# A change to a kernel

A Trainium2 kernel in Tile. Each change is traced through the code before it is run; then its result is given, and at the end why.

## The inputs

From the reference program:

~~~python
D_MODEL = 1024
BATCH = 1
SEQ = 1024
DEPTH = 1
MIX_WIDTH = D_MODEL
GDN_WIDTH = MIX_WIDTH // 2
GDN_HEAD_DIM = 64
GDN_HEADS = GDN_WIDTH // GDN_HEAD_DIM
GDN_CHUNK = 64
CONV_K = 5
SGU_WIDTH = MIX_WIDTH - GDN_WIDTH
SGU_GROUPS = 4
SGU_GROUP_DIM = SGU_WIDTH // SGU_GROUPS
SGU_CHUNK = 128
FF_DIM = 4 * D_MODEL
EPS = 1e-6
SPLIT_SIZES = (GDN_WIDTH, GDN_WIDTH, GDN_WIDTH, GDN_WIDTH,
               GDN_HEADS, GDN_HEADS, GDN_HEADS, GDN_HEADS,
               SGU_WIDTH, SGU_WIDTH)
SPLIT_POINTS = tuple(int(s) for s in np.cumsum(SPLIT_SIZES)[:-1])
IN_COLS = sum(SPLIT_SIZES)
kernel_name = "hybrid_gdn_sgu_encoder_block"
_first_inputs = setup_inputs
_narrow_inputs = setup_inputs
~~~

The reference program's inputs, by name, type and shape:

~~~text
x: float32 [1, 1024, 1024]
norm_mix: float32 [1, 1024]
w_in: float32 [1, 1024, 3104]
conv_w: float32 [1, 5, 1536]
a_log_fwd: float32 [1, 8]
dt_bias_fwd: float32 [1, 8]
a_log_bwd: float32 [1, 8]
dt_bias_bwd: float32 [1, 8]
gdn_norm: float32 [1, 64]
sgu_v_norm: float32 [1, 4, 128]
sgu_w: float32 [1, 4, 128, 128]
sgu_b: float32 [1, 4, 128]
sgu_out_norm: float32 [1, 4, 128]
w_out: float32 [1, 1024, 1024]
norm_ffn: float32 [1, 1024]
w_ff1: float32 [1, 1024, 4096]
w_ff2: float32 [1, 4096, 1024]
norm_final: float32 [1024]
~~~

## The kernel

This version passes the check below. Parts that the changes do not touch are left out, as marked.

~~~python
import math
from contextlib import ExitStack
import numpy as np
import concourse.bass as bass
import concourse.tile as tile
from concourse import mybir
from concourse._compat import with_exitstack
F32 = mybir.dt.float32
F32R = mybir.dt.float32r
I32 = mybir.dt.int32
AF = mybir.ActivationFunctionType
ALU = mybir.AluOpType
AX = mybir.AxisListType
PSUM = bass.MemoryType.PSUM
DRAM = bass.MemoryType.DRAM
P = 128
S = 1024
D = 1024
NT = D // P
NB = S // P
NH = 8
DH = 64
# ... lines 23 to 29 stand in the diff
    def head(self):
        while self.q:
            gen, at = self.q[0]
            if self.cost is None:
                self.ready = max(self.ready, at)
                self.cost = next(gen, None)
            while callable(self.cost) and self.cost():
                self.cost = next(gen, None)
            if self.cost is not None:
                break
            self.q.pop(0)
        return self.cost
class Kern:
    AHEAD = 4.0
    def __init__(self, tc, ctx, a, out):
# ... lines 45 to 51 stand in the diff
        w, end = cost.split(), ready
        for e, c in zip(w[::2], w[1::2]):
            if e == "lat":
                end = ready = ready + float(c)
                continue
            self.t[e] = max(self.t[e], ready) + float(c)
            end = max(end, self.t[e] + 0.2)
            if chain or e == "pe":
                ready = self.t[e] + 0.2
        return end
    def step(self, lane, chain=True):
        self.end = lane.ready = self.tick(lane.cost, lane.ready, chain)
        gen = lane.q[0][0]
        lane.cost = next(gen, None)
# ... lines 66 to 72 left out
    def run(self, *main, until=lambda: False):
        m = Lane()
        m.q = [(g, 0.0) for g in main]
        while not until():
            if main and m.head() is None:
                return
            lanes = [l for l in self.lanes.values() if isinstance(l.head(), str)]
            go = next((l for l in lanes if self.start(l) <= self.t["pe"]), None)
            if go is None and isinstance(m.cost, str):
                m.ready = self.t["pe"]
                self.step(m, False)
                continue
            if go is None:
                if not lanes:
                    assert not main and not any(l.q for l in self.lanes.values())
                    return
                go = min(lanes, key=self.start)
                self.t["pe"] = max(self.t["pe"], self.start(go))
            self.step(go)
    def idle(self, *lanes):
# ... lines 93 to 101 stand in the diff
        nc.gpsimd.tensor_tensor(out, in_, self.mhalf.broadcast_to(list(out.shape)), ALU.pow)
    def mm3(self, ps, lh, ll, rh, rl, start, stop):
        mm = self.nc.tensor.matmul
# ... lines 105 to 129 stand in the diff
        self.convw = sm[:, 8:68].rearrange("p (c t) -> p c t", t=5)
        self.sgub = sm[:, 68:72]
        self.nffn = sm[:, 72:80]
        self.ogain = sm[:, 80:84]
        self.gdng = sm[:, 84:85]
        self.mhalf = cp.tile([P, 1], F32, name="mhalf")
        nc.vector.memset(self.mhalf, -0.5)
        gr = cp.tile([P, 2, 16], F32, name="gater")
        nc.sync.dma_start(gr, a["gatep"].partition_broadcast(P))
        self.alog, self.dtb = gr[:, 0], gr[:, 1]
        self.cg = cp.tile([P, 2, NPAIR, NB, 2], F32, name="cg")
        self.eg = cp.tile([P, 2, NPAIR, NB, 2], F32, name="eg")
        self.kd = cp.tile([P, 2, NPAIR, NB, 2], F32, name="kd")
# ... lines 143 to 157 stand in the diff
        tb = slice(b * P, (b + 1) * P)
        for dt in dts:
# ... lines 160 to 216 stand in the diff
                f(*args)
        w = load(*items[0])
        for it, (kind, p, j) in enumerate(items):
            nxt = None
            if kind == "q":
                n = p * 3 + j - 2
                yield lambda: n < 0 or n in self.taps
                for h in range(2):
                    yield "pe 5.2 dve .6" + (" act 1 pool 2.3" if h else "")
                    if h == 0:
                        x = self.cvp.tile([P, S + 4], F32, tag="cx", name="cx", bufs=2)
                        nc.gpsimd.memset(x[:, 0:2], 0.0)
                        nc.gpsimd.memset(x[:, S + 2:S + 4], 0.0)
                    else:
                        nxt = load(*items[it + 1])
                    ps = self.psd()
                    th = slice(h * 512, h * 512 + 512)
                    for dt in range(NT):
                        self.mm3(ps, w[:, 0, dt], w[:, 1, dt], self.xh[dt][:, th], self.xl[dt][:, th],
                                 dt == 0, dt == NT - 1)
                    late.append((self.evac_qkv, ps, x, h, p, j))
# ... lines 238 to 254 stand in the diff
    def evac_qkv(self, ps, x, h, p, j):
        self.nc.vector.tensor_tensor(x[:, 2 + h * 512:514 + h * 512], ps, self.rrow[:, h * 512:h * 512 + 512],
                                     ALU.mult)
        if h == 1:
            self.side(f"conv{(p * 3 + j) % 2}", self.conv(p, j, x))
    def evac_sgu(self, ps, uv, i, g, h):
        b = h * 4 + i
# ... lines 262 to 281 stand in the diff
        nc.vector.tensor_tensor(s2, s, s, ALU.mult)
        nc.vector.tensor_scalar(e, s2, 1.0 / 17, 1.0 / 15, ALU.mult, ALU.add)
        nc.vector.tensor_tensor(e, e, s2, ALU.mult)
        for k in (13, 11, 9, 7, 5, 3):
            nc.vector.scalar_tensor_tensor(e, e, 1.0 / k, s2, ALU.add, ALU.mult)
# ... lines 287 to 329 stand in the diff
        acc = self.cvp.tile([P, S], F32, tag="ca", name="ca", bufs=2)
        cw = self.convw[:, p * 3 + j]
        nc.scalar.activation(acc, x[:, 0:S], AF.Copy, scale=cw[:, 0:1])
        for t in range(1, 5):
            yield "dve 1.2"
            nc.vector.scalar_tensor_tensor(acc, x[:, t:t + S], cw[:, t:t + 1], acc, ALU.mult, ALU.add)
        self.taps.add(p * 3 + j)
        yield "act 1.6"
        nc.scalar.activation(acc, acc, AF.Silu)
        if j < 2:
            n = self.cvp.tile([P, 2, 16], F32, tag="nrm", name="nrm", bufs=2)
# ... lines 341 to 347 stand in the diff
            tv = tok[:, h * 4:h * 4 + 4].rearrange("p b c -> p (b c)")
            nc.scalar.copy(tv, pt)
            if j < 2:
                nc.scalar.activation(pt, tv, AF.Square)
                nc.vector.tensor_reduce(n[:, 0, h * 8:h * 8 + 8], pt.rearrange("p (k d) -> p k d", d=DH), AX.X, ALU.add)
        if j < 2:
            yield "pool 3.3"
            self.rsqrt(n[:, 1], n[:, 0], mul=DH ** -0.5 if j == 0 else 1.0)
            yield "dve 1.1"
            tv = tok.rearrange("p b (t d) -> p (b t) d", d=DH)
            nc.vector.tensor_tensor(tv, tv, n[:, 1].unsqueeze(2).broadcast_to([P, 16, DH]), ALU.mult)
        nc.sync.dma_start(self.tok_d[p, j], tok.rearrange("p b c -> p (b c)"))
        for h in range(2 if j < 2 else 0):
            if h == 0:
# ... lines 362 to 368 stand in the diff
            nc.scalar.copy(self.cm[:, j, h * 512:h * 512 + 512], pt)
        self.ready[p] += 1
# ... lines 371 to 399 stand in the diff
            for w in (0, 1):
                yield "pe 1.4 dve 1.2"
                ps = self.psg()
                for b in range(NB):
                    for c in range(2):
                        ch = slice(b * P + c * 64, b * P + c * 64 + 64)
                        kq = cm[hh * 64:hh * 64 + 64]
                        nc.tensor.matmul(ps[c * 64:c * 64 + 64, b * 64:b * 64 + 64], kq[:, 1, ch], kq[:, w, ch],
                                         start=True, stop=True)
                pv = ps.rearrange("p (b i) -> p b i", i=64)
                for r in range(2):
                    dst = (n5 if w else A5)[:, r, :, hh]
                    nc.vector.tensor_tensor(dst, pv, n5[:, 0, :, hh] if r == w == 0 else dst, ALU.mult)
        self.gram += 1
        nc.sync.dma_start(self.a_d[p], A.rearrange("p u i -> p (u i)"))
        X = tkp.tile([P, 32, 32], F32, tag="lane", name="lane")
        for q in range(4):
            yield "dve 1.2"
# ... lines 418 to 423 stand in the diff
        nc.vector.tensor_copy(bu, self.beta[:, :, p].rearrange("p r b t -> p r (b t)"))
        nc.vector.transpose(bl, bu.rearrange("p r u -> p (r u)"))
        nc.vector.scalar_tensor_tensor(X, X, -1.0, bl.unsqueeze(1).broadcast_to([P, 32, 32]), ALU.mult, ALU.mult)
# ... lines 427 to 433 stand in the diff
            nc.vector.tensor_tensor(X[:, k + 1:32, 0:k], X[:, k + 1:32, 0:k], tv, ALU.add)
        yield "dve 2.6"
        nc.vector.memset(X.rearrange("p c r -> p (c r)")[:, 0:1024:33], 1.0)
        nc.vector.tensor_tensor(X, X, bl.unsqueeze(2).broadcast_to([P, 32, 32]), ALU.mult)
        V = tkp.tile([P, U, 32], F32, tag="V", name="V")
        VT = tkp.tile([P, U, 32], F32, tag="VT", name="VT")
        nc.vector.transpose(V.rearrange("p u c -> p c u"), X)
        yield "dve 1.2"
        nc.vector.transpose(VT.rearrange("p u r -> p r u"), X.rearrange("p c r -> p r c"))
        yt = tkp.tile([P, U, 32], F32, tag="lane", name="yt")
        for g in range(2):
            yield "pe 1.2 act 1"
            py = self.psg()
# ... lines 447 to 453 stand in the diff
                               py[q * 32:q * 32 + 32])
        yield "pe 2 act 2"
        T = self.tbd
        ph = self.psg()
        for q in (1, 3):
            qs = slice(q * 32, q * 32 + 32)
            q0 = slice(q * 32 - 32, q * 32)
            for u in range(16):
                nc.tensor.matmul(ph[q0, u * 32:u * 32 + 32], yt[qs, u], V[qs, u], start=True, stop=True)
                nc.tensor.matmul(ph[qs, u * 32:u * 32 + 32], V[qs, 16 + u], yt[qs, 16 + u], start=True, stop=True)
            for s_, r, o in ((q0, 0, 32), (qs, 1, 0)):
                nc.scalar.mul(T[s_, r * 16:r * 16 + 16, o:o + 32], ph[s_].rearrange("p (u j) -> p u j", j=32), -1.0)
        for q in range(4):
            yield "act 1.1"
            qs = slice(q * 32, q * 32 + 32)
            o = 32 * (q % 2)
# ... lines 470 to 483 stand in the diff
        u, v = uv[:, :, 0:P], uv[:, :, P:2 * P]
        n4 = [P, 4, P]
        def scaled(x):
            yield "act .5 dve .6"
            sq = self.psg().rearrange("p (b c) -> p b c", c=P)
            nc.scalar.activation(sq, x, AF.Square)
            n = sp.tile([P, 2, 4], F32, tag="sn", name="sn", bufs=2)
            nc.vector.tensor_reduce(n[:, 0], sq, AX.X, ALU.add)
            yield "pool 1.2"
            self.rsqrt(n[:, 1], n[:, 0], 1.0 / P)
            nc.gpsimd.tensor_tensor(x, x, n[:, 1].unsqueeze(2).broadcast_to(n4), ALU.mult)
# ... lines 495 to 511 left out
    def groups(self, p):
        for i, b in enumerate((0, 7, 1, 6, 2, 5, 3, 4)):
            self.side(f"g{(p * NB + i) % 3}", self.group(p, b))
    def state(self, p):
        if p not in self.st:
            sp = self.scanp
            self.st[p] = dict(MT=sp.tile([P, NB, 2, P], F32, tag="MT", name="MT"),
                              Pst=sp.tile([P, NB, 2, 2, DH], F32, tag="Pst", name="Pst"),
                              QT=sp.tile([P, NB, 2, P], F32, tag="QT", name="QT"),
                              oacc=sp.tile([P, NB, P], F32, tag="oacc", name="oacc"), done=set())
# ... lines 522 to 528 stand in the diff
        self.gi += 1
        qk = gp.tile([P, 2, 2, DH], F32, tag="qk", name="qk", bufs=3)
        vke = gp.tile([P, 2, 3, DH], F32, tag="vke", name="vke", bufs=3)
        tv = self.tok_d[p].rearrange("j p (b c) -> p j b c", c=P)
        nc.sync.dma_start(qk.rearrange("p j t d -> p j (t d)"), tv[:, 0:2, b])
        nc.sync.dma_start(vke[:, :, 0], tv[:, 2, b].rearrange("p (t d) -> p t d", d=DH))
        for src, dst in ((self.t_d, Tr), (self.a_d, Ar)):
            td = src[p].rearrange("p (r b t i) -> p r b t i", r=2, b=NB, t=2)
            for c in range(2):
                h = slice(c * 64, c * 64 + 64)
# ... lines 539 to 564 left out
        for l, ps in ((Kr, pp), (Ar, pa)):
# ... lines 566 to 589 left out
    def scan(self, p):
        nc = self.nc
        NC = 2 * NB
        ready = lambda b: lambda: p in self.st and {b, NB - 1 - b} <= self.st[p]["done"]
        yield ready(0)
        yield "dve .4"
        sp, st = self.scanp, self.st[p]
        s = sp.tile([P, NC, 2, DH], F32, tag="S", name="S", bufs=1)
# ... lines 598 to 630 left out
    def norm(self, p, oa):
        nc, sp = self.nc, self.scanp
        yield "act .5 dve .6 act .5 dve .6"
        z = sp.tile([P, NB, P], F32, tag="zp", name="zp", bufs=1)
# ... lines 635 to 641 left out
        self.rsqrt(n[:, 1], n[:, 0], 1.0 / DH)
        yield "dve 2.2"
        ok = oa.rearrange("p b (t d) -> p (b t) d", d=DH)
        nc.vector.tensor_tensor(ok, ok, n[:, 1].unsqueeze(2).broadcast_to([P, 16, DH]), ALU.mult)
        nc.vector.tensor_tensor(oa, oa, z, ALU.mult)
        yield from self.to_cm(oa, self.gdng, "A", p)
        self.normed.add(p)
    def to_cm(self, t, gain, *key):
        nc = self.nc
        yield lambda: self.mixes > 0
        for h in range(2):
# ... lines 653 to 659 stand in the diff
                nc.tensor.transpose(pt[:, i * P:i * P + P], t[:, h * 4 + i], self.ident)
            nc.scalar.activation(m[:, 0, hs], pt, AF.Copy, scale=gain)
            nc.vector.scalar_tensor_tensor(m[:, 1, hs], pt, gain, m[:, 0, hs].bitcast(F32), ALU.mult, ALU.subtract)
        self.done.add(key)
    def mix_b(self, g, after=()):
# ... lines 665 to 680 stand in the diff
        for it, (keys, h) in enumerate(todo):
            hs = slice(h * 512, h * 512 + 512)
            yield lambda: all(k in self.done for k in keys)
            mix = [self.mix[k] for k in keys]
            for b in range(NB):
                yield "pe 1.28 dve .6" + (" act 1 dve 1.2" if b == 3 else "")
                if b == 3 and it + 1 < len(todo):
                    nxt = load(*todo[it + 1])
                tb = slice(b * P, (b + 1) * P)
                ps = self.psd()
# ... lines 691 to 697 left out
    def phase3(self):
        nc, a, x1 = self.nc, self.a, self.x1
        with ExitStack() as ctx:
            xp = self.pool("xf", 1, ctx, reuse_waits="tile")
            wp = self.pool("wf", 1, ctx, reuse_waits="tile")
            ps = self.pool("ps3", 1, ctx, space=PSUM)
            ps1 = lambda: ps.tile([P, 512], F32, tag="f1", name="psf1", bufs=4)
            ps2 = lambda: ps.tile([P, 512], F32, tag="f2", name="psf2", bufs=4)
            ss = xp.tile([P, 2, NB], F32, name="ss2")
# ... lines 707 to 714 left out
            xh = [xp.tile([P, S], F32R, name=f"fh{dt}") for dt in range(NT)]
            xl = [xp.tile([P, S], F32R, name=f"fl{dt}") for dt in range(NT)]
            for h in range(2):
                hs = slice(h * 512, h * 512 + 512)
                for dt in range(NT):
                    pt = ps1()
                    for i in range(4):
                        nc.tensor.transpose(pt[:, i * P:i * P + P], x1[h * 4 + i][:, dt * P:(dt + 1) * P], self.ident)
                    g = self.nffn[:, dt:dt + 1]
                    nc.scalar.activation(xh[dt][:, hs], pt, AF.Copy, scale=g)
                    nc.vector.scalar_tensor_tensor(xl[dt][:, hs], pt, g, xh[dt][:, hs].bitcast(F32), ALU.mult,
                                                   ALU.subtract)
            CH = 4
            for c in range(NF // CH):
# ... lines 729 to 735 stand in the diff
                        pf = ps1()
                        for dt in range(NT):
                            ds = slice(dt * P, (dt + 1) * P)
                            self.mm3(pf, w[:, 0, ds], w[:, 1, ds], xh[dt][:, hs], xl[dt][:, hs], dt == 0, dt == NT - 1)
                        r = wp.tile([P, 512], F32, tag="relu", name="relu", bufs=2)
                        nc.scalar.activation(r, pf, AF.Relu)
                        nc.vector.tensor_tensor(r, r, r, ALU.mult)
                        nc.scalar.copy(f[:, 0, hs], r)
                        nc.vector.tensor_tensor(f[:, 1, hs], r, f[:, 0, hs].bitcast(F32), ALU.subtract)
# ... lines 745 to 751 stand in the diff
                        for i in range(CH):
                            self.mm3(pf, ff[i][:, 0, tb], ff[i][:, 1, tb], w2[i][:, 0], w2[i][:, 1], i == 0, i == CH - 1)
                        nc.vector.scalar_tensor_tensor(x1[b][:, ns], pf, r4[:, b:b + 1], x1[b][:, ns], ALU.mult,
                                                       ALU.add)
            nf = wp.tile([P, D], F32, tag="nf", name="nf", bufs=1)
            nc.sync.dma_start(nf, a["nfin"].partition_broadcast(P))
            fs = xp.tile([P, 2, NB], F32, name="fs")
            for b in range(NB):
                nc.scalar.activation(scr(), x1[b], AF.Square, accum_out=fs[:, 0, b:b + 1])
                self.rsqrt(fs[:, 1, b:b + 1], fs[:, 0, b:b + 1], 1.0 / D)
                nc.vector.scalar_tensor_tensor(x1[b], x1[b], fs[:, 1, b:b + 1], nf, ALU.mult, ALU.mult)
                nc.sync.dma_start(self.out[b], x1[b])
    def scratch(self):
        dp = self.pool("scratch", 1, space=DRAM)
        self.z_d = dp.tile([NB, P, 512], F32, name="z_d")
        self.rs_d = dp.tile([S], F32, name="rs_d")
        self.row_d = dp.tile([2, 3, 64, 64], F32, name="row_d")
        self.tok_d = dp.tile([NPAIR, 3, P, NB * P], F32, name="tok_d")
        self.a_d = dp.tile([NPAIR, P, 32 * 64], F32, name="a_d")
        self.t_d = dp.tile([NPAIR, P, 32 * 64], F32, name="t_d")
        self.sg_d = dp.tile([NB, P, 4, P], F32, name="sg_d")
    def build(self):
# ... lines 774 to 800 stand in the diff
        self.st, self.mix, self.mixes, self.done, self.normed = {}, {}, 0, set(), set()
        self.groupp = gp = self.pool("groupp", 2, right, **R)
        self.scanp = self.pool("scanp", 2, right, **R)
        self.ring, self.gi = [], 0
        for nm, k in (("Tr", 3), ("Ar", 3), ("Kr", 3)):
            self.ring.append([gp.tile([P, 2, 2, P], F32, name=f"{nm}{i}", bufs=1) for i in range(k)])
        for i in range(3):
            for x in self.ring:
                nc.gpsimd.memset(x[i], 0.0)
# ... lines 810 to 825 stand in the diff
        right.close()
        left.close()
        pctx.close()
        self.phase3()
# ... lines 830 to 832 left out
def constants():
    i = np.arange(P)
    same = (i[:, None] // 64) == (i[None, :] // 64)
    f = np.float32
    j, k = i[:, None] % 64, np.arange(64)[None, :]
    pre = (same & (i[:, None] <= i[None, :])).astype(f)
# ... lines 839 to 857 stand in the diff
    r["ws"] = c(np.stack([dtile(np.concatenate([su[:, g * P:(g + 1) * P], sv[:, g * P:(g + 1) * P]], 1), 2)
                          for g in range(4)]))
    cw = A["conv_w"][0].reshape(5, 3, NPAIR, P).transpose(3, 2, 1, 0).reshape(P, 60)
    og = A["sgu_out_norm"][0].T
    r["small"] = c(np.concatenate([
        A["norm_mix"][0].reshape(NT, P).T, cw, A["sgu_b"][0].T, A["norm_ffn"][0].reshape(NT, P).T, og,
        np.tile(A["gdn_norm"][0], 2)[:, None]], 1))
    r["gatep"] = c(np.stack([np.concatenate([A["a_log_fwd"][0], A["a_log_bwd"][0]]),
                             np.concatenate([A["dt_bias_fwd"][0], A["dt_bias_bwd"][0]])]))
    r["sgug"] = c(A["sgu_v_norm"][0].reshape(-1))
    r["sguw"] = c(A["sgu_w"][0].transpose(2, 0, 1))
# ... lines 869 to 886 left out
~~~

## The check

Each version is built for the chip and then run in the instruction-level simulator with its race detector on. The run must end, and the outputs must be finite and agree with the reference within bounds. A version can fail by a data race, a semaphore race, a deadlock, NaN or inf, wrong values, a read of memory that it has not written, or a refusal by the build. The simulator fills memory that was never written with NaN and refuses most reads of bytes that still belong to an earlier tile. Tile gives a tile its slot at its first write; tiles of one tag take their slots in the order in which the code first writes them, while other ready work may be reordered; a deadlock over slots is found when the kernel is built. The race detector takes semaphore waits and drains, with what follows from them, as order. Queue order serves between TensorE's matmuls and transposes, except in the row-tile case below; on another engine it does not order a compute instruction's write after an earlier compute instruction's read, whatever the distance. It also counts as data races, when nothing orders them, two engines on one PSUM bank and 32-partition quadrant, reads included; two matmuls from different row tiles of one tiling mode into one bank and quadrant; and two Pool instructions in which different Q7 cores both read or both write the same 16 partitions, the cores being counted from each operand's start partition. A wait on an engine's compute instruction covers its earlier compute instructions. Most reads of SBUF or PSUM bytes last written under another tensor's name are refused, padding included.

## Change 1, to the kernel above

~~~diff
--- before.py
+++ after.py
@@ -23,7 +23,6 @@
 NPAIR = NH // 2
 NF = 32
 EPS = 1e-6
-DBG = {}
 class Lane:
     def __init__(self):
         self.q, self.cost, self.ready = [], None, 0.0
@@ -45,7 +44,7 @@
         self.tc, self.nc, self.ctx, self.a, self.out = tc, tc.nc, ctx, a, out
         self.t = dict(pe=0.0, dve=0.0, act=0.0, pool=0.0)
         self.end = 0.0
-        self.lanes = {k: Lane() for k in ("scan", "norm", "chunk", "conv0", "conv1", "g0", "g1", "g2", "sgu", "mix")}
+        self.lanes = {k: Lane() for k in ("scan", "norm", "gate", "chunk", "prep", "conv0", "conv1", "g0", "g1", "g2", "sgu", "mix")}
     def side(self, lane, *gens):
         self.lanes[lane].q += [(g, self.end) for g in gens]
     def tick(self, cost, ready, chain=True):
@@ -93,9 +92,6 @@
         return lambda: not any(self.lanes[k].head() for k in lanes)
     def pool(self, name, bufs=1, ctx=None, **kw):
         return (ctx or self.ctx).enter_context(self.tc.tile_pool(name=name, bufs=bufs, **kw))
-    def dbg(self, name, ap):
-        if name in DBG:
-            self.nc.sync.dma_start(DBG[name], ap)
     def rsqrt(self, out, in_, scale=1.0, mul=1.0):
         nc = self.nc
         nc.gpsimd.tensor_scalar(in_, in_, scale / mul ** 2, EPS / mul ** 2, ALU.mult, ALU.add)
@@ -105,25 +101,24 @@
         mm(ps, lh, rh, start=start, stop=False)
         mm(ps, lh, rl, start=False, stop=False)
         mm(ps, ll, rh, start=False, stop=stop)
-    def load_w(self, src, shape, raw_pool, w_pool, tag="w"):
+    def load_w(self, src, raw, w, lo):
         nc = self.nc
-        raw = raw_pool.tile([P] + shape, F32, tag="raw", name="raw", bufs=2)
         nc.sync.dma_start(raw, src)
-        w = w_pool.tile([P, 2] + shape, F32R, tag=tag, name="w", bufs={"w": 3, "wo": 4, "w1": 2, "w2": 5, "sguw": 1}[tag])
         nc.scalar.copy(w[:, 0], raw)
-        lo = nc.gpsimd if tag in ("w", "sguw") else nc.vector
         lo.tensor_tensor(w[:, 1], raw, w[:, 0].bitcast(F32), ALU.subtract)
         return w
+    def load_in(self, src, shape):
+        raw = self.rawp.tile([P] + shape, F32, tag="raw", name="raw")
+        w = self.wp.tile([P, 2] + shape, F32R, tag="w", name="w")
+        return self.load_w(src, raw, w, self.nc.gpsimd)
     def consts(self):
         nc, a = self.nc, self.a
         cp = self.cp = self.pool("const")
-        c = cp.tile([P, 128 * 5 + 64 * 3], F32, name="cst")
+        c = cp.tile([P, 128 + 64 * 3], F32, name="cst")
         nc.sync.dma_start(c, a["cst"])
         self.ident = c[:, 0:128]
-        self.tri = [c[:, 128:256], c[:, 256:384]]
-        self.half = [c[:, 384:512], c[:, 512:640]]
-        self.mask_a = c[:, 640:768].rearrange("p (r i) -> p r i", i=64)
-        self.i64 = c[:, 768:832]
+        self.mask_a = c[:, 128:256].rearrange("p (r i) -> p r i", i=64)
+        self.i64 = c[:, 256:320]
         sm = cp.tile([P, 8 + 60 + 4 + 8 + 4 + 1], F32, name="smallc")
         nc.sync.dma_start(sm, a["small"])
         self.nmix = sm[:, 0:8]
@@ -143,15 +138,18 @@
         self.gl = cp.tile([P, NPAIR, NB, 2, 2], F32, name="gl")
         self.beta = cp.tile([P, 2, NPAIR, NB, 2], F32, name="beta")
         self.rstd = cp.tile([P, NB], F32, name="rstd")
-    def load_x(self, dt, xp, rawp):
+    def load_x(self, dt, xp):
         nc = self.nc
-        raw = rawp.tile([P, S], F32, tag="raw", name="xraw")
-        nc.sync.dma_start(raw, self.a["xT"][dt])
+        raw = self.rawp.tile([P, S], F32, tag="raw", name="xraw")
         h = xp.tile([P, S], F32R, name=f"xh{dt}")
         l = xp.tile([P, S], F32R, name=f"xl{dt}")
         g = self.nmix[:, dt:dt + 1]
-        nc.scalar.activation(h, raw, AF.Copy, scale=g)
-        nc.vector.scalar_tensor_tensor(l, raw, g, h.bitcast(F32), ALU.mult, ALU.subtract)
+        k = 2 if dt == 0 else 1
+        for i in range(k):
+            s = slice(i * S // k, (i + 1) * S // k)
+            nc.sync.dma_start(raw[:, s], self.a["xT"][dt][:, s])
+            nc.scalar.activation(h[:, s], raw[:, s], AF.Copy, scale=g)
+            nc.vector.scalar_tensor_tensor(l[:, s], raw[:, s], g, h[:, s].bitcast(F32), ALU.mult, ALU.subtract)
         self.xh.append(h)
         self.xl.append(l)
     def tok_mm(self, ps, b, w, dts):
@@ -160,57 +158,54 @@
             wd = w[dt // 4]
             self.mm3(ps, self.xh[dt][:, tb], self.xl[dt][:, tb], wd[:, 0, dt % 4], wd[:, 1, dt % 4],
                      dt == 0, dt == NT - 1)
-    def z_gates(self, xp, gp, zp):
-        nc, a, rawp, wp = self.nc, self.a, self.rawp, self.wp
-        gt = zp.tile([P, NB, 32], F32, name="gt")
+    def first(self, xp):
+        nc, a = self.nc, self.a
+        N = 288
+        tmp = self.tkp.tile([P, 1024], F32, tag="V", name="tmp")
+        sml = self.tkp.tile([P, 1024], F32, tag="VT", name="sml")
+        ss = sml[:, 0:NB]
         acc = [self.psd() for _ in range(3)] + [self.psg() for _ in range(5)]
-        w1 = []
-        for dt in range(NT):
-            if dt % 4 == 0:
-                w1.append(self.load_w(a["wz"][1, dt // 4], [4, 272], rawp, wp))
-            self.load_x(dt, xp, rawp)
-            for b in range(NB):
-                self.tok_mm(acc[b][:, :272], b, w1, [dt])
-        w0 = [self.load_w(a["wz"][0, h], [4, 272], rawp, wp) for h in range(2)]
-        zraw = zp.tile([P, 2, NB, 272], F32, name="zraw")
-        for b in range(NB):
-            (nc.vector.tensor_copy if b % 2 else nc.scalar.copy)(zraw[:, 1, b], acc[b][:, :272])
-        ss = zp.tile([P, NB], F32, name="ss")
-        for b in range(NB):
-            xr = rawp.tile([P, D], F32, tag="raw", name="xtok")
+        w = []
+        def sumsq(b):
+            xr = self.rawp.tile([P, D], F32, tag="raw", name="xtok")
             nc.sync.dma_start(xr, a["x"][b])
             nc.scalar.activation(xr, xr, AF.Square, accum_out=ss[:, b:b + 1])
+        for dt in range(NT):
+            if dt in (0, 2, 5):
+                k = 2 if dt == 0 else 3
+                t = self.load_in(a["wz1"][:, dt:dt + k], [k, N])
+                w += [t[:, :, i] for i in range(k)]
+            self.load_x(dt, xp)
+            if dt >= 2:
+                sumsq(dt - 2)
+            for b in range(NB):
+                tb = slice(b * P, (b + 1) * P)
+                self.mm3(acc[b][:, :N], self.xh[dt][:, tb], self.xl[dt][:, tb], w[dt][:, 0], w[dt][:, 1],
+                         dt == 0, dt == NT - 1)
+        sumsq(6)
+        sumsq(7)
+        self.rsqrt(self.rstd, ss, 1.0 / D)
+        gt = tmp[:, 0:256].rearrange("p (b c) -> p b c", b=NB)
         for b in range(NB):
-            pz = self.psd()
-            self.tok_mm(pz[:, :272], b, w0, range(NT))
-            nc.vector.tensor_copy(zraw[:, 0, b], pz[:, :272])
-        self.rsqrt(self.rstd, ss, 1.0 / D)
-        rst = self.psg()
-        nc.tensor.transpose(rst[:NB, :P], self.rstd, self.ident)
-        rsr = zp.tile([NB, P], F32, name="rsr")
-        nc.vector.tensor_copy(rsr, rst[:NB, :P])
-        nc.sync.dma_start(self.rs_d.rearrange("(b t) -> b t", t=P), rsr)
-        self.rrow = gp.tile([P, S], F32, name="rrow")
-        nc.sync.dma_start(self.rrow, self.rs_d.partition_broadcast(P))
-        nc.vector.tensor_tensor(gt, zraw[:, 1, :, 240:272], self.rstd.unsqueeze(2).broadcast_to([P, NB, 32]), ALU.mult)
-        for b in range(NB):
-            zt = zp.tile([P, 512], F32, tag="zt", name="zt", bufs=2)
-            nc.scalar.activation(zt[:, 0:272], zraw[:, 0, b], AF.Silu, scale=self.rstd[:, b:b + 1])
-            nc.scalar.activation(zt[:, 272:512], zraw[:, 1, b, :240], AF.Silu, scale=self.rstd[:, b:b + 1])
-            nc.sync.dma_start(self.z_d[b], zt)
-        self.gates(gt, zp)
+            nc.vector.tensor_scalar(gt[:, b], acc[b][:, 256:288], self.rstd[:, b:b + 1], None, ALU.mult)
+            self.evac_z(acc[b], b, 1)
+        return gt, tmp, sml
+    def evac_z(self, ps, b, h):
+        nc = self.nc
+        z = self.sgup.tile([P, 256], F32, tag="zt", name="zt")
+        nc.scalar.activation(z, ps[:, 0:256], AF.Silu, scale=self.rstd[:, b:b + 1])
+        nc.sync.dma_start(self.z_d[b, :, h * 256:h * 256 + 256], z)
     def project(self):
         nc = self.nc
         late, self.taps, self.uv = [], set(), 2
-        cms = {}
         qkv = lambda p: [("q", p, j) for j in range(3)]
         items = []
         for p in range(NPAIR):
-            items += qkv(p) + [("s", p, 0)]
+            items += qkv(p) + [("z", 0, 0)] * (p == 0) + [("s", p, 0)]
         def load(kind, p, j):
             if kind == "q":
-                return self.load_w(self.a["wqkv"][p * 3 + j], [NT, P], self.rawp, self.wp)
-            return [self.load_w(self.a["ws"][p, h], [4, 256], self.rawp, self.wp) for h in range(2)]
+                return self.load_in(self.a["wqkv"][p * 3 + j], [NT, P])
+            return [self.load_in(self.a["ws"][p, h] if kind == "s" else self.a["wz0"][h], [4, 256]) for h in range(2)]
         def flush(n):
             while len(late) > n:
                 f, *args = late.pop(0)
@@ -238,17 +233,18 @@
                     flush(1)
             else:
                 for h in range(2):
-                    yield lambda: self.uv > 0
+                    if kind == "s":
+                        yield lambda: self.uv > 0
                     for i in range(4):
                         yield "pe 2.6 act .4" + (" act 1 pool 2.3" if h and i == 1 else "")
-                        if i == 0:
+                        if i == 0 and kind == "s":
                             self.uv -= 1
                             uv = self.sgup.tile([P, 4, 256], F32, tag="uv", name="uv", bufs=2)
                         if h and i == 1 and it + 1 < len(items):
                             nxt = load(*items[it + 1])
                         ps = self.psd()
                         self.tok_mm(ps[:, :256], h * 4 + i, w, range(NT))
-                        late.append((self.evac_sgu, ps, uv, i, p, h))
+                        late.append((self.evac_sgu, ps, uv, i, p, h) if kind == "s" else (self.evac_z, ps, h * 4 + i, 0))
                         flush(1)
             w = nxt
         flush(0)
@@ -262,20 +258,31 @@
         self.nc.scalar.activation(uv[:, i], ps[:, :256], AF.Gelu, scale=self.rstd[:, b:b + 1])
         if i == 3:
             self.side("sgu", self.sgu(g, h, uv))
-    def gates(self, gt, gp):
+    def gates(self, gt, tmp, sml):
         nc = self.nc
         n = [P, NB, 16]
+        sums = self.tkp.tile([P, 4, P], F32, tag="lane", name="sums")
+        nc.sync.dma_start(sums, self.a["sums"])
+        carve = lambda i: tmp[:, 256 + i * 128:384 + i * 128]
+        e, t, s, s2 = (carve(i).rearrange("p (b c) -> p b c", b=NB) for i in range(4))
+        yield "pe .2 dve .2 lat 4"
+        rst = self.psg()
+        nc.tensor.transpose(rst[:NB, :P], self.rstd, self.ident)
+        rsr = sml[:NB, 128:256]
+        nc.vector.tensor_copy(rsr, rst[:NB, :P])
+        nc.sync.dma_start(self.rs_d.rearrange("(b t) -> b t", t=P), rsr)
+        nc.sync.dma_start(self.rrow, self.rs_d.partition_broadcast(P))
+        yield "act 4"
         ba = self.beta
-        e = gp.tile(n, F32, name="ge")
         for r in range(2):
             nc.scalar.activation(ba[:, r].rearrange("p q b t -> p b q t"),
                                  gt[:, :, r * 8:r * 8 + 8].rearrange("p b (q t) -> p b q t", t=2), AF.Sigmoid)
-        t = gp.tile(n, F32, name="gtt")
+        ea = sml[:, 8:24]
+        nc.scalar.activation(ea, self.alog, AF.Exp)
         nc.vector.tensor_tensor(t, gt[:, :, 16:32], self.dtb.unsqueeze(1).broadcast_to(n), ALU.add)
         nc.scalar.activation(e, t, AF.Abs)
         nc.scalar.activation(e, e, AF.Exp, scale=-1.0)
-        s = gp.tile(n, F32, name="gs")
-        s2 = gp.tile(n, F32, name="gs2")
+        yield "dve 5"
         nc.vector.tensor_scalar(s2, e, 2.0, None, ALU.add)
         nc.vector.reciprocal(s, s2)
         nc.vector.tensor_tensor(s, s, e, ALU.mult)
@@ -287,43 +294,44 @@
         nc.vector.scalar_tensor_tensor(e, e, 1.0, s, ALU.add, ALU.mult)
         nc.vector.tensor_scalar(t, t, 0.0, None, ALU.max)
         nc.vector.scalar_tensor_tensor(t, e, 2.0, t, ALU.mult, ALU.add)
-        ea = gp.tile([P, 16], F32, name="ea")
-        nc.scalar.activation(ea, self.alog, AF.Exp)
         nc.vector.scalar_tensor_tensor(t, t, -1.0, ea.unsqueeze(1).broadcast_to(n), ALU.mult, ALU.mult)
+        yield "pe .6 dve .3"
         pc = self.psg()
         for r in range(2):
             g = t[:, :, r * 8:r * 8 + 8].rearrange("p b (q t) -> p q b t", t=2)
-            nc.tensor.matmul(pc[:, r * 64:r * 64 + 64], self.tri[r], g, start=True, stop=True)
+            nc.tensor.matmul(pc[:, r * 64:r * 64 + 64], sums[:, r], g, start=True, stop=True)
         for r in range(2):
             g = t[:, :, r * 8:r * 8 + 8].rearrange("p b (q t) -> p q b t", t=2)
             for c in range(2):
-                nc.tensor.matmul(pc[:, 128 + (r * 2 + c) * 64:192 + (r * 2 + c) * 64], self.half[c], g,
+                nc.tensor.matmul(pc[:, 128 + (r * 2 + c) * 64:192 + (r * 2 + c) * 64], sums[:, 2 + c], g,
                                  start=True, stop=True)
         v = lambda x: x.rearrange("p r q b t -> p r (q b t)")
         w = pc[:, 0:128].rearrange("p (r k) -> p r k", r=2)
         nc.vector.tensor_copy(v(self.cg), w)
-        nc.scalar.activation(v(self.eg), v(self.cg), AF.Exp)
         tot = pc[:, 128:384].rearrange("p (r c k) -> p r c k", r=2, c=2)
         for c in range(2):
             h = slice(c * 64, c * 64 + 64)
             nc.vector.tensor_tensor(v(self.kd)[h], tot[h, :, c], v(self.cg)[h], ALU.subtract)
-        nc.scalar.activation(v(self.kd), v(self.kd), AF.Exp)
         for r in range(2):
             h = slice(r * 64, r * 64 + 64)
             nc.scalar.activation(self.gl[h].rearrange("p q b t c -> p (q b t) c"),
                                  tot[h, r].rearrange("p c k -> p k c"), AF.Exp)
+        yield "pe .1 dve .4 lat 2"
         pt = self.psg()
         nc.tensor.transpose(pt[:, :P], self.cg.rearrange("p r q b t -> p (r q b t)"), self.ident)
-        row = gp.tile([P, 2, 64], F32, name="cgrow")
+        row = tmp[:, 768:896].rearrange("p (c i) -> p c i", c=2)
         nc.vector.tensor_copy(row, pt[:, :P].rearrange("p (c i) -> p c i", c=2))
-        neg = gp.tile([P, 2, 64], F32, name="cgneg")
+        neg = tmp[:, 896:1024].rearrange("p (c i) -> p c i", c=2)
         nc.vector.tensor_scalar(neg[64:128], row[64:128], -1.0, None, ALU.mult)
+        for c in range(2):
+            for k, src in enumerate((row[0:64], neg[64:128], row[64:128])):
+                nc.sync.dma_start(self.row_d[c, k], src[:, c])
         self.ncg = self.cp.tile([P, 2, NPAIR, NB, 2], F32, name="ncg")
         nc.vector.tensor_copy(self.ncg[:, 0], self.cg[:, 0])
         nc.vector.tensor_scalar(self.ncg[:, 1], self.cg[:, 1], -1.0, None, ALU.mult)
-        for c in range(2):
-            for k, src in enumerate((row[0:64], neg[64:128], row[64:128])):
-                nc.sync.dma_start(self.row_d[c, k], src[:, c])
+        nc.scalar.activation(v(self.eg), v(self.cg), AF.Exp)
+        nc.scalar.activation(v(self.kd), v(self.kd), AF.Exp)
+        self.side("prep", *(self.prep(p) for p in range(NPAIR)))
     def conv(self, p, j, x):
         nc = self.nc
         yield "act 1.1"
@@ -341,7 +349,7 @@
         for h in range(2):
             yield "pe .5 act .5" + (" act .5 dve .6" if j < 2 else "")
             if h == 0:
-                tok = self.tkp.tile([P, NB, P], F32, tag="tok", name="tok", bufs=2)
+                tok = self.tkx.tile([P, NB, P], F32, tag="tok", name="tok", bufs=2)
             pt = self.psg()
             for b in range(4):
                 nc.tensor.transpose(pt[:, b * P:(b + 1) * P], acc[:, (h * 4 + b) * P:(h * 4 + b + 1) * P], self.ident)
@@ -362,7 +370,7 @@
                 yield lambda: self.gram == p
             yield "pe .5 act .5"
             if self.cmp != p:
-                self.cmp, self.cm = p, self.tkp.tile([P, 2, S], F32, tag="cm", name="cm")
+                self.cmp, self.cm = p, self.tkx.tile([P, 2, S], F32, tag="cm", name="cm")
             pt = self.psg()
             for b in range(4):
                 nc.tensor.transpose(pt[:, b * P:(b + 1) * P], tok[:, h * 4 + b], self.ident)
@@ -371,29 +379,39 @@
         if self.ready[p] == 3:
             self.side("chunk", self.stage1(p, self.cm))
     def prep(self, p):
-        nc, tkp = self.nc, self.tkp
-        n = tkp.tile([P, 32, 64], F32, tag="n", name="n")
-        A = tkp.tile([P, 32, 64], F32, tag="A", name="A")
-        ps = slice(p * 16, p * 16 + 16)
-        for c in range(2):
-            h = slice(c * 64, c * 64 + 64)
-            rd = self.row_d[c, :, ps].rearrange("r k i -> r (k i)")
-            nc.sync.dma_start(n[h].rearrange("p (r u) i -> p r (u i)", r=2), rd[0:2].partition_broadcast(64))
-            nc.sync.dma_start(A[h, 16:32].rearrange("p u i -> p (u i)"), rd[2].partition_broadcast(64))
+        nc, tkp = self.nc, self.tkx
         b16 = lambda x: x.rearrange("p b t -> p (b t)").unsqueeze(2).broadcast_to([P, 16, 64])
-        bm = lambda m: m.unsqueeze(1).broadcast_to([P, 16, 64])
-        for v, part, m in ((n[:, 0:16], self.ncg[:, 0, p], 0), (n[:, 16:32], self.ncg[:, 1, p], 0),
-                           (A[:, 16:32], self.cg[:, 1, p], 1)):
+        rows = slice(p * 16, p * 16 + 16)
+        def load(v, k):
+            for c in range(2):
+                nc.sync.dma_start(v[c * 64:c * 64 + 64].rearrange("p u i -> p (u i)"),
+                                  self.row_d[c, k, rows].rearrange("k i -> (k i)").partition_broadcast(64))
+        def decay(v, part, m):
             nc.gpsimd.tensor_tensor(v, v, b16(part), ALU.subtract)
             nc.scalar.activation(v, v, AF.Abs)
             nc.scalar.activation(v, v, AF.Exp, scale=-1.0)
-            nc.gpsimd.tensor_tensor(v, v, bm(self.mask_a[:, m]), ALU.mult)
-        self.nA = n, A
+            nc.gpsimd.tensor_tensor(v, v, self.mask_a[:, m].unsqueeze(1).broadcast_to([P, 16, 64]), ALU.mult)
+        yield lambda: self.gram >= p
+        yield "lat 4"
+        A = tkp.tile([P, 32, 64], F32, tag="A", name="A")
+        load(A[:, 16:32], 2)
+        yield "pool 1.9 act 2 pool 2.3"
+        decay(A[:, 16:32], self.cg[:, 1, p], 1)
+        yield lambda: self.nfree >= p
+        yield "lat 3"
+        n = tkp.tile([P, 32, 64], F32, tag="n", name="n")
+        for r in range(2):
+            load(n[:, r * 16:r * 16 + 16], r)
+        for r in range(2):
+            yield "pool 1.9 act 2 pool 2.3"
+            decay(n[:, r * 16:r * 16 + 16], self.ncg[:, r, p], 0)
+        self.nA[p] = n, A
     def stage1(self, p, cm):
         nc, tkp = self.nc, self.tkp
         U = 32
+        yield lambda: p in self.nA
         yield "lat .1"
-        n, A = self.nA
+        n, A = self.nA[p]
         n5 = n.rearrange("p (r b t) i -> p r b t i", r=2, b=NB)
         A5 = A.rearrange("p (r b t) i -> p r b t i", r=2, b=NB)
         for hh in range(2):
@@ -418,6 +436,10 @@
             qs = slice(q * 32, q * 32 + 32)
             o = 32 * (q % 2)
             nc.vector.transpose(X[qs], n[qs, :, o:o + 32].rearrange("p u j -> p j u"))
+        yield "act 1"
+        nod = tkp.tile([P, U, 32], F32, tag="nod", name="nod")
+        nc.scalar.copy(nod, n[:, :, 32:64])
+        self.nfree += 1
         yield "dve 2"
         bl = tkp.tile([P, 32], F32, tag="bl", name="bl")
         bu = tkp.tile([P, 2, 16], F32, tag="bu", name="bu")
@@ -427,7 +449,7 @@
         for k in range(30, 0, -1):
             yield "dve .8"
             m = 31 - k
-            t = tkp.tile([P, 240], F32, tag="lt", name="lt", bufs=2)
+            t = tkp.tile([P, 240], F32, tag="lt", name="lt")
             tv = t[:, :m * k].rearrange("p (c r) -> p c r", r=k)
             nc.vector.tensor_tensor(tv, X[:, k:k + 1, 0:k].broadcast_to([P, m, k]),
                                     X[:, k + 1:32, k:k + 1].broadcast_to([P, m, k]), ALU.mult)
@@ -447,7 +469,7 @@
             for u in range(16):
                 for q in (0, 2):
                     nc.tensor.matmul(py[q * 32 + 32:q * 32 + 64, u * 32:u * 32 + 32],
-                                     n[q * 32:q * 32 + 32, g * 16 + u, 32:64], VT[q * 32:q * 32 + 32, g * 16 + u],
+                                     nod[q * 32:q * 32 + 32, g * 16 + u], VT[q * 32:q * 32 + 32, g * 16 + u],
                                      start=True, stop=True)
             for q in (1, 3):
                 nc.scalar.copy(yt[q * 32:q * 32 + 32, g * 16:g * 16 + 16].rearrange("p u r -> p (u r)"),
@@ -470,14 +492,13 @@
             nc.scalar.copy(T[qs, 0:16, o:o + 32], V[qs, 0:16])
             nc.scalar.copy(T[qs, 16:32, o:o + 32], VT[qs, 16:32])
         nc.sync.dma_start(self.t_d[p], T.rearrange("p u i -> p (u i)"))
-        if p + 1 < NPAIR:
-            yield "pool 12"
-            self.prep(p + 1)
+        self.solved.add(p)
     def sgu_init(self):
         nc, sp = self.nc, self.sgup
         self.sgv = sp.tile([P, 512], F32, name="sgv")
         nc.sync.dma_start(self.sgv, self.a["sgug"].partition_broadcast(P))
-        self.sgw = self.load_w(self.a["sguw"], [4, P], self.rawp, sp, tag="sguw")
+        raw = self.rawp.tile([P, 4, P], F32, tag="raw", name="raw")
+        self.sgw = self.load_w(self.a["sguw"], raw, sp.tile([P, 2, 4, P], F32R, name="sgw"), nc.gpsimd)
     def sgu(self, g, h, uv):
         nc, sp = self.nc, self.sgup
         gv, ws = self.sgv, self.sgw
@@ -522,7 +543,7 @@
         return self.st[p]
     def group(self, p, b):
         nc, gp = self.nc, self.groupp
-        yield lambda: p < 2 or p - 2 in self.normed
+        yield lambda: p in self.solved and (p < 2 or p - 2 in self.normed)
         yield "lat 4"
         st = self.state(p)
         Tr, Ar, Kr = (x[self.gi % len(x)] for x in self.ring)
@@ -653,7 +674,7 @@
             yield "pe .5 act .5 dve .7"
             if h == 0:
                 self.mixes -= 1
-                m = self.mix[key] = self.outp.tile([P, 2, S], F32R, tag="mix", name="mix", bufs=4)
+                m = self.mix[key] = self.mixp.tile([P, 2, S], F32R, tag="mix", name="mix", bufs=4)
             pt = self.psg()
             hs = slice(h * 512, h * 512 + 512)
             for i in range(4):
@@ -665,16 +686,27 @@
         yield lambda: all(k in self.mix for k in after)
         yield lambda: self.mixes > 0
         yield "lat 4"
-        t = self.outp.tile([P, NB, P], F32, tag="tmp", name="sgt", bufs=2)
+        t = self.mixp.tile([P, NB, P], F32, tag="tmp", name="sgt", bufs=2)
         self.nc.sync.dma_start(t, self.sg_d[:, :, g].rearrange("b t c -> t b c"))
         yield from self.to_cm(t, self.ogain[:, g:g + 1], "B", g)
     def outproj(self, *rounds):
-        nc, op = self.nc, self.outp
+        nc, tkx, tkp = self.nc, self.tkx, self.tkp
+        yield self.idle("conv0", "conv1", "chunk")
+        yield "lat .1"
+        t = [tkx.tile([P, 2, D], F32, tag=k, name="x1") for k in ("cm", "n", "A")]
+        self.x1 = [t[b // 2][:, b % 2] for b in range(6)] + [tkx.tile([P, D], F32, tag="tok", name="x1", bufs=2) for _ in range(2)]
+        for b in range(NB):
+            nc.sync.dma_start(self.x1[b], self.a["x"][b])
+        raw = tkp.tile([P, 4, 512], F32, tag="tbd", name="raw")
+        count = [0]
         def load(keys, h):
             ws = []
             for k, i in keys:
+                c = count[0] % 4
+                count[0] += 1
+                w = tkp.tile([P, 2, 512], F32R, tag=("V", "VT", "lane", "nod")[c], name="wo")
                 src = self.a["wo"][i + (4 if k == "B" else 0)][:, h * 512:h * 512 + 512]
-                ws.append(self.load_w(src, [512], op, op, tag="wo"))
+                ws.append(self.load_w(src, raw[:, c], w, nc.vector))
             return ws
         todo = [(keys, h) for keys in rounds for h in range(2)]
         w = load(*todo[0])
@@ -729,7 +761,8 @@
                 ff = []
                 for i in range(CH):
                     ft = c * CH + i
-                    w = self.load_w(a["w1"][ft].rearrange("p t f -> p (t f)"), [D], wp, wp, tag="w1")
+                    w = self.load_w(a["w1"][ft].rearrange("p t f -> p (t f)"), wp.tile([P, D], F32, tag="raw", name="raw", bufs=2),
+                                    wp.tile([P, 2, D], F32R, tag="w1", name="w1", bufs=2), nc.vector)
                     f = wp.tile([P, 2, S], F32R, tag="ff", name="ff", bufs=5)
                     for h in range(2):
                         hs = slice(h * 512, h * 512 + 512)
@@ -745,7 +778,9 @@
                     ff.append(f)
                 for n in range(2):
                     ns = slice(n * 512, n * 512 + 512)
-                    w2 = [self.load_w(a["w2"][c * CH + i][:, ns], [512], wp, wp, tag="w2") for i in range(CH)]
+                    w2 = [self.load_w(a["w2"][c * CH + i][:, ns], wp.tile([P, 512], F32, tag="raw", name="raw", bufs=2),
+                                      wp.tile([P, 2, 512], F32R, tag="w2", name="w2", bufs=5), nc.vector)
+                          for i in range(CH)]
                     for b in range(NB):
                         tb = slice(b * P, (b + 1) * P)
                         pf = ps2()
@@ -774,27 +809,26 @@
         nc, a = self.nc, self.a
         self.scratch()
         self.consts()
-        pctx, left, right, zctx = ExitStack(), ExitStack(), ExitStack(), ExitStack()
+        pctx, left, side, right = ExitStack(), ExitStack(), ExitStack(), ExitStack()
         ps = self.pool("ps", 1, pctx, space=PSUM)
         self.psd = lambda: ps.tile([P, 512], F32, tag="d", name="psd", bufs=3)
         self.psg = lambda: ps.tile([P, 512], F32, tag="g", name="psg", bufs=5)
-        R = dict(side="right", reuse_waits="tile")
+        L, R = dict(reuse_waits="tile"), dict(side="right", reuse_waits="tile")
         xp = self.pool("xg", 1, right, **R)
-        gp = self.gp1 = self.pool("gatesp", 1, right, **R)
+        self.rrow = self.pool("rowp", 1, right, **R).tile([P, S], F32, name="rrow")
         self.rawp = self.pool("rawp", 2, right, **R)
         self.wp = self.pool("wp", 3, right, **R)
-        zp = self.pool("zp", 1, zctx)
+        self.tkx = self.pool("tkx", 1, **L)
+        self.tkp = self.pool("tkp", 1, left, **L)
+        self.cvp = self.pool("cvp", 1, side, **L)
+        self.sgup = self.pool("sgup", 1, side, **L)
         self.xh, self.xl = [], []
-        self.z_gates(xp, gp, zp)
-        zctx.close()
-        self.cvp = self.pool("cvp", 1, left, reuse_waits="tile")
-        self.tkp = self.pool("tkp", 1, left, reuse_waits="tile")
-        self.sgup = self.pool("sgup", 1, left, reuse_waits="tile")
+        self.gram, self.nfree, self.nA, self.solved, self.cmp, self.ready = 0, 0, {}, set(), -1, [0] * NPAIR
+        self.side("gate", self.gates(*self.first(xp)))
         self.sgu_init()
-        self.tbd = self.tkp.tile([P, 32, 64], F32, name="tbd")
+        self.tbd = self.tkp.tile([P, 32, 64], F32, tag="tbd", name="tbd")
         nc.gpsimd.memset(self.tbd, 0.0)
-        self.prep(0)
-        self.gram, self.cmp, self.ready = 0, -1, [0] * NPAIR
+        self.t.update(dve=2.0, act=4.0, pool=3.0)
         self.run(self.project())
         right.close()
         right = ExitStack()
@@ -810,16 +844,11 @@
         for p in range(NPAIR):
             self.groups(p)
             self.side("scan", self.scan(p))
-        self.run(until=self.idle("conv0", "conv1", "sgu", "chunk"))
-        left.close()
-        left = ExitStack()
-        xp = self.pool("x1p", 1, reuse_waits="tile")
-        self.x1 = [xp.tile([P, D], F32, name=f"x1_{b}") for b in range(NB)]
-        self.outp = self.pool("outp", 1, left, reuse_waits="tile")
+        self.run(until=self.idle("conv0", "conv1", "sgu"))
+        side.close()
+        self.mixp = self.pool("mixp", 1, left, **L)
         self.mixes = 4
         self.side("mix", self.mix_b(0), self.mix_b(1), self.mix_b(2, [("A", 1)]), self.mix_b(3))
-        for b in range(NB):
-            nc.sync.dma_start(self.x1[b], a["x"][b])
         A = lambda *p: [("A", i) for i in p]
         B = lambda *g: [("B", i) for i in g]
         self.run(self.outproj(B(0, 1), A(0, 1), B(2, 3), A(2, 3)))
@@ -839,19 +868,19 @@
     suf = (same & (i[:, None] >= i[None, :])).astype(f)
     h0 = np.repeat((i[:, None] < 64).astype(f), P, 1)
     return np.ascontiguousarray(np.concatenate([
-        np.eye(P, dtype=f), pre, suf, h0, 1 - h0,
-        (j <= k).astype(f), (j >= k).astype(f),
-        (j == k).astype(f)], 1))
+        np.eye(P, dtype=f), (j <= k).astype(f), (j >= k).astype(f), (j == k).astype(f)], 1)), \
+        np.ascontiguousarray(np.stack([pre, suf, h0, 1 - h0], 1))
 def layouts(i):
     A = {k: np.asarray(v) for k, v in i.items()}
     c = np.ascontiguousarray
     x = A["x"][0]
     w = A["w_in"][0]
-    r = {"cst": constants()}
+    r = dict(zip(("cst", "sums"), constants()))
     r["x"] = c(x.reshape(NB, P, D))
     r["xT"] = c(x.T.reshape(NT, P, S))
     dtile = lambda m, n: c(m.reshape(n, NT // n, P, -1).transpose(0, 2, 1, 3))
-    r["wz"] = c(np.stack([dtile(w[:, 1536 + 272 * h:1808 + 272 * h], 2) for h in range(2)]))
+    r["wz0"] = dtile(w[:, 1536:1792], 2)
+    r["wz1"] = dtile(w[:, 1792:2080], 1)[0]
     r["wqkv"] = c(np.stack([dtile(w[:, j * 512 + p * P:j * 512 + (p + 1) * P], 1)[0]
                             for p in range(NPAIR) for j in range(3)]))
     su, sv = w[:, 2080:2592], w[:, 2592:3104]
~~~

### Trace

1. Hunks in order.
- `DBG` and `dbg` are removed; lanes "gate" and "prep" are added.
- `load_w` takes its tiles from the caller; `load_in` uses tag "raw" (bufs 2) and "w" (bufs 3).
- `cst` shrinks to 320 columns; `tri`/`half` move to input `sums`.
- `load_x` splits dt 0 into two halves.
- `z_gates` becomes `first`: N=288, 8 PSUM accumulators, `tmp` (tag V), `sml` (tag VT), `evac_z` (tag zt).
- `project` gains item "z" after `qkv(0)`.
- `gates` becomes a generator; `sums` uses tag "lane"; the `rrow` DMA moves here.
- `tok`, `cm`, `n`, `A` move to pool `tkx`.
- `prep` becomes a generator gated by `gram` and `nfree`.
- `stage1`: new `nod`, `lt` drops to bufs 1, `solved`.
- `sgu_init`, `group`, `to_cm`, `mix_b`: pool and gate changes.
- `outproj`: `x1` and weights take over old tags.
- Phase 3 passes its tiles explicitly.
- `build`: new pool order and lifetimes. `constants` and `layouts` follow.

2. Constants and layout. `cst` holds eye 128 plus three 64-wide masks, 320 columns; `mask_a` 128:256 and `i64` 256:320 match. `sums` is [128,4,128] as pre, suf, h0, 1-h0, matching `sums[:, r]` and `sums[:, 2 + c]`. `wz0` covers 1536:1792; `wz1` covers 1792:2080, z in columns 0:256 and gates in 256:288. `evac_z(..., 1)` writes `z_d[..., 256:512]` and the "z" item writes 0:256, so z is fully covered.

3. Weight slots in `first`. Loads at dt 0, 2, 5 with k 2, 3, 3 give `w[0..7]`; three tiles fit three "w" slots. Size is 2·3·288·4 = 6912 B, under the 8192 B of the q weights. Each "raw" tile is consumed right after its DMA. `sumsq` runs for b 0..5 in the loop, then 6 and 7. Each `acc[b]` has its own bank and one `start` at dt 0. No slot cycle forms.

4. Carving. `tmp`: gt 0:256, e/t/s/s2 256:768, row 768:896, neg 896:1024. `sml`: ss 0:8, ea 8:24, rsr 128:256. The ranges are disjoint and each is written before it is read. `neg` is read only on 64:128, where it is written.

5. Is `self.rrow` written before its first read? The writer is `nc.sync.dma_start(self.rrow, self.rs_d.partition_broadcast(P))`, after the first yield of `gates`, so it is traced at the first `step` of lane "gate". The reader is `evac_qkv`. `project`, item q(0,0): h=0 appends, `flush(1)` keeps it; h=1 appends, `flush(1)` traces the read. The gate lane must therefore step before the second main step. `self.end` is 0.0, so `ready` is 0. The body of `start` (lines 66 to 72) is left out. The printed lines give `AHEAD = 4.0`, `t` = dve 2, act 4, pool 3, pe 0. The first cost, "pe .2 dve .2 lat 4", starts with pe. Pass 1 tests `start <= 0`. If it fails, the main step raises `t["pe"]` to 5.2, while `t["dve"]` becomes 2.6 or about 6.0 because "pe" advances `ready`; pass 2 tests against 5.2. With pe first and ready 0 the printed values favour the gate stepping in time. This is the thinnest margin so far, and it is not proved.

6. Tags V, VT, lane with one slot. `stage1(0)` allocates X (lane), V and VT; these slots are safe if `tmp`, `sml`, `sums` have all their accesses traced by then. `stage1` begins with `yield lambda: p in self.nA`; `nA[0]` is set by `prep(0)`, which is queued by the last line of `gates`. All gate accesses come earlier. `self.ncg` is created before that line too. `cp` allocating late while other pools stand open happened in the passing version as well, and the tile is the same size, 512 B.

7. `prep` slots, trips by hand. p=0: both gates pass. p=1: `gram >= 1` follows `self.gram += 1`, and `dma_start(self.a_d[p], A...)` is traced in the same step before any yield, so the old A has no later reader. `nfree >= 1` follows the four transposes and `nc.scalar.copy(nod, n[:, :, 32:64])`; the later matmul now reads `nod`. p=3 needs gram 3 and nfree 3, given by `stage1(2)`. The lanes differ, so no generator waits on itself. Is `n` fully written for the copy over 128 partitions? `load` covers c 0 and 1 and r 0 and 1: all of it. A[:, 0:16] is written at r=w=0 from `n5[:, 0]`, before w=1 overwrites `n`.

8. `decay` on Pool. Both Pool instructions span 128 partitions from 0 on all operands, so each core keeps its own 16. ScalarE steps lie between them, and Tile orders those. `nod` and `VT` slices start at the same partition q·32, as the matmul needs; outputs go to quadrants 1 and 3 for the two row tiles.

9. PSUM in `gates`. `pc` is now read by VectorE, then by ScalarE for `gl`, all before the next yield, so `psg` holds no tile across a yield. Two engines on one tile's bank are serialised by Tile. `late` keeps one `psd` pending of three.

10. `group`. It now can overlap `stage1` only after `p in self.solved`, set after the `t_d[p]` DMA is traced; `a_d[p]` and `tok_d[p]` come earlier. The DRAM reads follow their writes.

11. `side.close()` follows `idle("conv0", "conv1", "sgu")`. Chunk may still run, but `stage1` uses only `tkp`, `tkx` and `psg`. `cvp` and `sgup` are the newest left-side pools, so the release is in stack order; `mixp` opens above `tkp` and both close with `left`. `tkx` survives for phase 3.

12. `outproj`. `yield self.idle(...)` is callable; `run` steps the other lanes while it is false. `idle` on "chunk": `stage1(3)` waiting on a callable is truthy, so not idle. After it, cm, n, A (8192 B each, equal to [2,1024] fp32), tok (2×4096 B) and tbd (8192 B, [4,512]) have no remaining reader; `x1` is DMA-written under its own tile. `wo` is 2·512·4 = 4096 B, equal to V, VT, lane, nod. Rotation: load 0 takes c 0,1; load 1 at b==3 of trip 0 takes 2,3; load 2 in trip 1 takes 0,1, whose matmuls ended in trip 0; load 7 takes 2,3. No slot is requested while its readers lie ahead. Reuse of `raw[:, c]` is a write after read within one tile, tracked by Tile. The mix lane needs `mixes > 0` and `outproj` frees them (lines 691 to 697 are left out); chunk does not depend on mixes, so the idle gate opens.

13. Space, first phase, KiB per partition. Right: xg 64, rrow 4, raw 8, w 24 = 100. tkx: tok 8, cm 8, n 8, A 8 = 32. tkp: V, VT, lane, nod 16, tbd 8, lt 1, bl/bu 0.25 = 25.25. cvp: about 16.3. sgup: uv 8, sgv 2, sgw 4, zt 1, plus tiles left out. const: about 4.5, down 2. The sum is about 193 plus unseen tiles, against about 208 given by the Trainium skill, "SBUF — State Buffer". Net growth is nod 4 + zt 1 − lt 1 − cst 2 = 2 KiB. In the second phase mixp (40) replaces cvp and sgup (31 or more), with x1p and outp gone. Phase 3 keeps tkx at 32, equal to the old x1p.

14. Weighing. No fault follows from the printed lines. The riskiest new access is the read of `self.rrow` in `evac_qkv`; it is closed by `self.side("gate", ...)` being queued at time 0 before `self.run(self.project())`, with `flush(1)` delaying the read to the second main step. Space and slot cycles come next. The forecast is a pass.

Verdict before the run: it passes the check (chance of passing: 66 in 100).

### Result

The version passed the check.

## Why change 1 passed

A near version produced NaN or inf:

~~~text
NonfiniteError: t_d_62 has 16384 nan elements, 100%
~~~

From that version to this one:

~~~diff
--- before.py
+++ after.py
@@ -493,4 +493,5 @@
             nc.scalar.copy(T[qs, 16:32, o:o + 32], VT[qs, 16:32])
         nc.sync.dma_start(self.t_d[p], T.rearrange("p u i -> p (u i)"))
+        self.solved.add(p)
     def sgu_init(self):
         nc, sp = self.nc, self.sgup
@@ -543,5 +544,5 @@
     def group(self, p, b):
         nc, gp = self.nc, self.groupp
-        yield lambda: p < 2 or p - 2 in self.normed
+        yield lambda: p in self.solved and (p < 2 or p - 2 in self.normed)
         yield "lat 4"
         st = self.state(p)
@@ -823,5 +824,5 @@
         self.sgup = self.pool("sgup", 1, side, **L)
         self.xh, self.xl = [], []
-        self.gram, self.nfree, self.nA, self.cmp, self.ready = 0, 0, {}, -1, [0] * NPAIR
+        self.gram, self.nfree, self.nA, self.solved, self.cmp, self.ready = 0, 0, {}, set(), -1, [0] * NPAIR
         self.side("gate", self.gates(*self.first(xp)))
         self.sgu_init()
~~~

The weakest place was the DRAM hand-off through `t_d`. `stage1(p)` writes it in its last DMA, `nc.sync.dma_start(self.t_d[p], T.rearrange(...))`, and `group(p, b)` loads it from another lane.

The rule comes from the code: Tile orders a read after a write only when the write is traced first, and the lane scheduler decides the trace order. The Trainium skill, "DMA: Bandwidth & Descriptors", states that a DMA reading what another DMA wrote must wait for that DMA's completion.

`self.solved.add(p)` follows the store with no yield between them. `yield lambda: p in self.solved and (...)` holds `group` until then, so every load is traced after its store.

The near version's gate, `p < 2 or p - 2 in self.normed`, says nothing about `stage1(p)`. Its message reports 16384 NaN elements of `t_d`, 100%. That equals 64 partitions × 2 (r) × 2 (t) × 64 (i), so it is likely one half-`c` load for one `b`, made before the store. The message does not name `p`.

The same gate stood in the earlier passing kernel. For `p` 2 and 3, `yield lambda: self.mixes > 0` in `to_cm` and the `idle` on "chunk" before `self.mixes = 4` tied it to `stage1` there; for `p` 1 the gate was open, so that pair was likely protected only by `stage1(p)` finishing earlier in the lane schedule. On the near version a chip would likely read stale HBM (not run). The simulator pass settles nothing about the chip.

The trace in hindsight. Step 10 decided it, naming `p in self.solved` after the `t_d[p]` store; step 14 ranked the `rrow` read above that risk.

Step 5: "becomes 2.6 or about 6.0"; the value is 6.0, from max(2, 5.4) + 0.6.

Step 11: "uses only `tkp`, `tkx` and `psg`"; `stage1` also reads `self.beta` from the const pool and writes `a_d` and `t_d`, all of which outlive `side.close()`.

Step 13: "const: about 4.5"; the printed tiles add to 4856 B, 4.7 KiB. Its "Net growth ... 2 KiB" also leaves out that the [4, 272] weight loads are gone: each "w" slot shrinks from 8704 B to 8192 B and each "raw" slot from 4352 B to 4096 B, 3 × 512 + 2 × 256 = 2 KiB, so the net growth is about 0.

Step 5 rested on the unprinted `start`, step 12 on the unprinted release of `mixes`, step 13 on unseen tiles. The pass settles all three for this build: `rrow` is traced before its read, no slot cycle forms, and space suffices.

To carry over. When a change retimes generator lanes that pass data through a DRAM scratch tile, check for each index that the consumer's gate names the producer's completion, set right after the store is traced. A gate on some other stage's progress holds only by schedule timing, unless that stage itself can only get there after the store is traced.
